# A change to a kernel

A Trainium2 kernel in Tile for eight cores. Each change is traced through the code before it is run; then its result is given, and at the end why.

## The inputs

From the reference program:

~~~python
D_MODEL = 2048
BATCH = 1
SEQ = 256
DEPTH = 1
CHUNK = 64
N_META = 16
D_MIX = D_MODEL
ATTN_WIDTH = D_MIX // 2
N_DIFF_HEADS = 8
DIFF_HEAD_DIM = ATTN_WIDTH // (2 * N_DIFF_HEADS)
V_HEAD_DIM = 2 * DIFF_HEAD_DIM
ROT_DIM = DIFF_HEAD_DIM // 4
ROPE_THETA = 500000.0
Q_BLOCK = 128
SSD_WIDTH = D_MIX - ATTN_WIDTH
SSD_HEAD_DIM = 64
N_SSD_HEADS = SSD_WIDTH // SSD_HEAD_DIM
N_SSD_GROUPS = 2
HEADS_PER_GROUP = N_SSD_HEADS // N_SSD_GROUPS
D_STATE = 128
CONV_WIDTH = 4
CONV_DIM = SSD_WIDTH + 2 * N_SSD_GROUPS * D_STATE
D_FF = 5632
EPS = 1e-6
IN_PROJ_DIM = 3 * ATTN_WIDTH + SSD_WIDTH + CONV_DIM + N_SSD_HEADS
kernel_name = "hymba_diffattn_ssd_macaron_block"
_first_inputs = setup_float32
~~~

The reference program's inputs, by name, type and shape, before any split over the cores:

~~~text
x: bfloat16 [1, 256, 2048]
meta_tokens: bfloat16 [16, 2048]
ffn1_norm: bfloat16 [1, 2048]
ffn1_w_gate: bfloat16 [1, 2048, 5632]
ffn1_w_up: bfloat16 [1, 2048, 5632]
ffn1_w_down: bfloat16 [1, 5632, 2048]
mix_norm: bfloat16 [1, 2048]
w_in: bfloat16 [1, 2048, 5648]
q_norm: bfloat16 [1, 64]
k_norm: bfloat16 [1, 64]
lambda_q1: bfloat16 [1, 64]
lambda_k1: bfloat16 [1, 64]
lambda_q2: bfloat16 [1, 64]
lambda_k2: bfloat16 [1, 64]
attn_out_norm: bfloat16 [1, 128]
conv_w: bfloat16 [1, 4, 1536]
conv_b: bfloat16 [1, 1536]
dt_bias: bfloat16 [1, 16]
a_log: bfloat16 [1, 16]
d_skip: bfloat16 [1, 16]
ssd_norm: bfloat16 [1, 1024]
w_out: bfloat16 [1, 2048, 2048]
ffn2_norm: bfloat16 [1, 2048]
ffn2_w_gate: bfloat16 [1, 2048, 5632]
ffn2_w_up: bfloat16 [1, 2048, 5632]
ffn2_w_down: bfloat16 [1, 5632, 2048]
~~~

## The kernel

This version passes the check below. Parts that the changes do not touch are left out, as marked.

~~~python
from contextlib import ExitStack
import numpy as np
import ml_dtypes
from concourse import mybir
import concourse.bass as bass
F32 = mybir.dt.float32
BF = mybir.dt.bfloat16
AF = mybir.ActivationFunctionType
OP = mybir.AluOpType
AX = mybir.AxisListType
RG = [list(range(8))]
T = 272
NM = 16
TS = (0, 16, 144)
# ... lines 15 to 18 left out
def input_shard_spec():
    c = ("core_a", "core_b", "hbm")
    col = (None, None, c)
    return {
        "ffn1_w_gate": col, "ffn1_w_up": col, "ffn1_w_down": (None, c, None),
        "ffn2_w_gate": col, "ffn2_w_up": col, "ffn2_w_down": col,
        "w_out": col,
    }
def _consts():
    bf = ml_dtypes.bfloat16
    ident = np.eye(128, dtype=np.float32)
# ... lines 30 to 42 left out
    big = np.concatenate([ident, ct, -negm, blk, perm, am], axis=1).astype(bf)
# ... lines 44 to 62 left out
def _body(tc, nc, ins, outs):
# ... lines 64 to 66 left out
    TT = nc.vector.tensor_tensor
    TSc = nc.vector.tensor_scalar
    STT = nc.vector.scalar_tensor_tensor
    mm = nc.tensor.matmul
    with tc.sbuf_pool(name="wp", bufs=3) as wp, tc.sbuf_pool(name="cp", bufs=1) as cp, \
            tc.psum_pool(name="pp", bufs=8) as pp:
        fstack, mstack = ExitStack(), ExitStack()
        fp = fstack.enter_context(tc.sbuf_pool(name="fp", bufs=1))
        def ps(dt=F32):
            return pp.tile([128, 512] if dt == F32 else [128, 1024], dt, tag="ps", name="ps")
# ... lines 77 to 83 left out
        attall = cp.tile([128, 8, 256], BF, name="attall")
        ssdall = cp.tile([128, 8, 256], BF, name="ssdall")
        meta_sb = attall[0:16, :, :].rearrange("p r f -> p (r f)")
# ... lines 87 to 97 left out
        ident = big[:, 0:128]
# ... lines 99 to 106 left out
        def wdma(out, in_, cost, after=None):
# ... lines 108 to 119 left out
        def gu_parts(names):
            tiles = [wtile() for _ in names]
# ... lines 122 to 124 left out
        def load_d(name, after=None):
# ... lines 126 to 154 left out
        for i, n in enumerate(("dt_bias", "a_log", "d_skip")):
            nc.gpsimd.dma_start(out=hv[:, 2 * i:2 * i + 2],
                                in_=ins[n][0:1, bass.ds(pidg * 2, 2)].broadcast_to([128, 2]))
        lamv = cp.tile([128, 4, 64], BF, name="lamv")
        for i, n in enumerate(("lambda_q1", "lambda_k1", "lambda_q2", "lambda_k2")):
            nc.gpsimd.dma_start(out=lamv[:, i, :], in_=ins[n][0:1, :].broadcast_to([128, 64]))
# ... lines 161 to 172 left out
        for i, o in ((26, 1024), (30, 1088), (0, 1280), (4, 1344)):
            nc.gpsimd.dma_start(out=rows[i:i + 4, :].rearrange("p (h f) -> p h f", h=2),
                                in_=cw[:, bass.ds(grpg * 128 + o, 64)].unsqueeze(1).broadcast_to([4, 2, 64]))
# ... lines 176 to 178 left out
        for i, n in ((37, "q_norm"), (38, "k_norm")):
            nc.gpsimd.dma_start(out=rows[i:i + 1, :].rearrange("p (h f) -> p h f", h=2),
                                in_=ins[n][:, :].unsqueeze(1).broadcast_to([1, 2, 64]))
# ... lines 182 to 188 left out
        epsc = cp.tile([128, 1], F32, name="epsc")
        nc.vector.memset(epsc[:], EPS)
# ... lines 191 to 194 left out
        def warm(n, cols=512, p=None):
            p = ps() if p is None else p
            for _ in range(n):
                mm(p[:, 0:cols], lhsT=onesb[:], rhs=warmt[:, 0:cols], start=True, stop=True)
        ss = cp.tile([128, 3], F32, name="ss")
        nc.vector.memset(ss[:], 1.0)
        warm(5)
        ident32 = cp.tile([128, 128], F32, name="ident32")
        nc.vector.tensor_copy(out=ident32[:], in_=ident)
        ident2 = cp.tile([128, 128], F32, name="ident2")
        nc.gpsimd.tensor_scalar(out=ident2[:], in0=ident, scalar1=2.0, scalar2=None, op0=OP.mult)
        nc.scalar.preload_act_table_set("natural_log_exp_and_others")
        p = ps(BF)
        nc.tensor.transpose(p[:, 0:16], rows1[:], ident[0:16, 0:16])
        warm(3)
# ... lines 210 to 213 left out
        def build_xT(g, n, eng):
            p = ps(BF)
            pv = p[:].rearrange("p (a t) -> p a t", a=4)
            for i in range(n):
                sl = slice((g + i) * 128, (g + i + 1) * 128)
                for a in range(2):
                    nc.tensor.transpose(pv[:, i, a * 128:a * 128 + 128], x_sb[:, a, sl], ident)
            for i in range(n):
                if eng == 0:
                    TSc(out=xT[:, g + i, 16:T], in0=pv[:, i, :], scalar1=wf1[:, g + i:g + i + 1], scalar2=None, op0=OP.mult)
                else:
                    nc.scalar.activation(out=xT[:, g + i, 16:T], in_=pv[:, i, :], func=AF.Copy, scale=wf1[:, g + i:g + i + 1])
        build_xT(0, 2, 0)
        p = ps(BF)
        for i in range(2):
            nc.tensor.transpose(p[:, i * 128:i * 128 + 128], meta2[:, i * 128:i * 128 + 128], ident)
        for i in range(2):
            TT(out=xT[:].rearrange("p (g i) t -> p i g t", i=2)[:, i, :, 0:16],
               in0=p[:, i * 128:i * 128 + 128].rearrange("p (t g) -> p g t", g=8),
               in1=wf1[:].rearrange("p (g i) -> p i g", i=2)[:, i, :].unsqueeze(2).broadcast_to([128, 8, 16]), op=OP.mult)
        build_xT(2, 2, 1)
        build_xT(4, 2, 0)
        build_xT(6, 2, 1)
        def bcast_rows(r, n, out_sb, owns):
            dg = cp.tile([128, 3, 128], F32, tag="dg", name="dg", bufs=2)
            TT(out=dg[:, 0:n, :], in0=ident32[:].unsqueeze(1).broadcast_to([128, n, 128]),
               in1=r[:, 0:n].unsqueeze(2).broadcast_to([128, n, 128]), op=OP.mult)
            p = ps()
            for i, (a, b) in enumerate(owns):
                mm(p[:, a:b], lhsT=onesf[:], rhs=dg[:, i, 0:b - a], start=True, stop=True)
            nc.vector.tensor_copy(out=out_sb, in_=p[:, 0:owns[-1][1]])
        BX, BZ, BK, BQ, BV, BBC = range(6)
        BB, BC = 6, 7
        h0 = cp.tile([128, 2, T], F32, name="h0")
        colv = cp.tile([128, 64], F32, name="colv")
        def col(i):
            return colv[:, i:i + 1]
        dgc = cp.tile([128, 4, 128], BF, name="dgc")
        dgb = cp.tile([128, 3, 128], BF, name="dgb")
        idd = cp.tile([128, 64], BF, name="idd")
        dg2 = cp.tile([128, 16, 64], BF, name="dg2")
# ... lines 255 to 260 stand in the diff
        bcp = cp.tile([128, T], BF, name="bcp")
        vtok = cp.tile([128, 3, 128], BF, name="vtok")
        xdt = cp.tile([128, 3, 2, 64], BF, name="xdt")
        def prep_pe():
            p = ps(BF)
            nc.tensor.transpose(p[:, 0:64], rows[:], ident[0:64, 0:64])
            nc.vector.tensor_copy(out=colv[:], in_=p[:, 0:64])
            p = ps(BF)
            pv = p[:, 0:2 * T].rearrange("p (a t) -> p a t", a=2)
            for i in range(2):
                sl = slice(i * 128, i * 128 + 128)
                nc.tensor.transpose(pv[:, i, 0:16], mo[:, sl], ident[0:16, 0:16])
                nc.tensor.transpose(pv[:, i, 16:144], xo[:, 0, sl], ident)
                nc.tensor.transpose(pv[:, i, 144:272], xo[:, 1, sl], ident)
            nc.vector.tensor_copy(out=h0[:], in_=pv)
        aexp = cp.tile([128, 2], F32, name="aexp")
        sca = cp.tile([128, 4], F32, name="sca")
        def prep_lam():
            nc.vector.tensor_copy(out=hvf[:], in_=hv[:])
            lt = cp.tile([128, 2, 64], F32, name="lt")
            lv = lamv[:].rearrange("p (a b) d -> p a b d", b=2)
            TT(out=lt[:], in0=lv[:, :, 0, :], in1=lv[:, :, 1, :], op=OP.mult)
            nc.vector.tensor_reduce(out=ls[:], in_=lt[:], axis=AX.X, op=OP.add)
            nc.scalar.activation(out=aexp[:], in_=hvf[:, 2:4], func=AF.Exp)
            elam = cp.tile([128, 2], F32, name="elam")
            nc.scalar.activation(out=elam[:], in_=ls[:], func=AF.Exp)
            nlam = cp.tile([128, 1], F32, name="nlam")
            TT(out=nlam[:], in0=elam[:, 1:2], in1=elam[:, 0:1], op=OP.subtract)
            TSc(out=nlam[:], in0=nlam[:], scalar1=-0.2, scalar2=None, op0=OP.add)
            lab = cp.tile([128, 1], F32, name="lab")
            STT(out=lab[:], in0=nlam[:], scalar=-1.0, in1=nlam[:], op0=OP.mult, op1=OP.max)
            TSc(out=lab[:], in0=lab[:], scalar1=1.0, scalar2=None, op0=OP.max)
            nc.vector.reciprocal(out=sca[:, 0:1], in_=lab[:])
            TT(out=sca[:, 1:2], in0=sca[:, 0:1], in1=nlam[:], op=OP.mult)
            TSc(out=lab[:], in0=sca[:, 0:1], scalar1=sca[:, 0:1], scalar2=EPS, op0=OP.mult, op1=OP.mult)
            TSc(out=sca[:, 2:3], in0=lab[:], scalar1=1e-37, scalar2=None, op0=OP.max)
# ... lines 297 to 302 stand in the diff
                TSc(out=dgc[:, i, :], in0=ident, scalar1=col(22 + i), scalar2=0.5, op0=OP.mult, op1=OP.mult)
            for i in range(3):
                TSc(out=dgb[:, i, :], in0=ident, scalar1=col(34 + i), scalar2=0.5, op0=OP.mult, op1=OP.mult)
            TT(out=idd[:], in0=ident[:, 0:64], in1=ident[:, 64:128], op=OP.add)
            for n, i in enumerate((26, 30, 0, 4)):
                for j in range(4):
                    TSc(out=dg2[:, 4 * n + j, :], in0=idd[:], scalar1=col(i + j), scalar2=0.5, op0=OP.mult, op1=OP.mult)
            nc.vector.memset(xr[BX][:, 0:3], 0.0)
            nc.vector.memset(bcall[:, :, 0:3], 0.0)
            nc.vector.memset(vtok[:, 0, :], 0.0)
        def prep_tabs():
            for i, (b, sc) in enumerate(((BQ, 0.125), (BK, 1.0))):
                TSc(out=tabs[b][:, 0, :], in0=ctab, scalar1=col(37 + i), scalar2=sc, op0=OP.mult, op1=OP.mult)
                TSc(out=tabs[b][:, 1, :], in0=stab, scalar1=col(37 + i), scalar2=sc, op0=OP.mult, op1=OP.mult)
        def ffn_act(pg, pu, rbc, N, out, rows_=128, out2=None):
            gs = cp.tile([128, T], F32, tag="gs", name="gs", bufs=2)
            us = cp.tile([128, T], F32, tag="us", name="us", bufs=2)
            sg = gs
            R = rows_
            TT(out=gs[0:R, 0:N], in0=pg, in1=rbc[0:R, :], op=OP.mult)
            nc.scalar.activation(out=sg[0:R, 0:N], in_=gs[0:R, 0:N], func=AF.Silu)
            TT(out=us[0:R, 0:N], in0=pu, in1=(rbc[64:128, :] if R == 64 else rbc), op=OP.mult)
            TT(out=out, in0=sg[0:R, 0:N], in1=us[0:R, 0:N], op=OP.mult)
            if out2 is not None:
                TT(out=out2, in0=sg[0:R, 0:N], in1=us[0:R, 0:N], op=OP.mult)
        def bc(cc, sem, out, in_):
            return cc.remote_dma_broadcast_einops(out, in_, remote_sem=sem, repeat="R p f -> S p R f")
        def send_act(cc, j, N, act, aall, ahalf):
            if j < 5:
                bc(cc, cc.sems[j], aall[:, j, :, 0:N], act[:, j, 0:N])
            else:
                bc(cc, cc.sems[5], ahalf[0:64, 1:9, 0:N], act[0:64, 5, 0:N])
                bc(cc, cc.sems[6], ahalf[64:128, 0:8, 0:N], act[0:64, 5, 0:N])
        def wait_act(cc, N, aall, ahalf):
            for j in range(5):
                cc.wait_inc(cc.sems[j], 16, acquire=[aall[:, j, :, 0:N]])
            cc.wait_inc(cc.sems[5], 16, acquire=[ahalf[0:64, 1:9, 0:N]])
            cc.wait_inc(cc.sems[6], 16, acquire=[ahalf[64:128, 0:8, 0:N]])
        def kof(aall, ahalf):
            return [(R * 5 + j, aall[:, j, R, :]) for j in range(5) for R in range(8)] + \
                   [(40 + s, ahalf[:, 2 * s + 1, :]) for s in range(4)]
# ... lines 344 to 349 left out
        TSc(out=stm[:], in0=ident32[0:2, 1:2], scalar1=-1.0, scalar2=None, op0=OP.mult)
        hsq = [cp.tile([128, T], BF, name="hsq%d" % i) for i in range(2)]
        def h_send(cc, sem, i, psum, half_w, base_w, scalar, base, h, N):
            last = STT(out=hpay[i][:, 0:N], in0=psum, scalar=half_w, in1=base_w, op0=OP.mult, op1=OP.add)
            bc(cc, sem, hall[i][:, :, 0:N], hpay[i][:, 0:N])
            def keep():
                STT(out=h, in0=psum, scalar=scalar, in1=base, op0=OP.mult, op1=OP.add)
                nc.scalar.activation(out=hsq[i][:, 0:N], in_=h, func=AF.Square)
            return last, keep
        def st_send(cc, sem, sqs, N, st, stall):
            p = ps()
# ... lines 361 to 363 left out
            copied = STT(out=st[:, 0:N], in0=sthi[:, 0:N], scalar=stm[:], in1=p[0:2, 0:N], op0=OP.mult, op1=OP.add)
            cc.remote_dma_broadcast_einops(stall[:, 0:N], st[:, 0:N], remote_sem=sem, repeat="R p f -> S (R p) f")
            return copied
        def rstd(out, in_, width):
            nc.scalar.activation(out=out, in_=in_, func=AF.Ln, scale=1.0 / width, bias=epsc[:])
            nc.scalar.activation(out=out, in_=out, func=AF.Exp, scale=-0.5)
        def st_rows(stall, N, width, out):
            p = ps()
            mm(p[:, 0:N], lhsT=onesb[0:16, :], rhs=stall[:, 0:N], start=True, stop=True)
            rstd(out, p[:, 0:N], width)
# ... lines 374 to 382 left out
        rbc2 = cp.tile([128, T], F32, name="rbc2")
        with tc.collective(replica_groups=RG, shared_outs=[parr[0][:], parr[1][:], hall[0][:], hall[1][:], hstall[:]], sems=5) as cc:
            pgu = [ps() for _ in range(6)]
            for kg in range(0, 16, 4):
                if kg == 12:
                    prep_lam()
                    nc.scalar.preload_act_table_set("silu_and_others")
                for i, w in enumerate((g1, u1)):
                    if kg == 4 and i == 1:
                        build_xT(8, 4, 0)
                        build_xT(12, 4, 1)
                        nc.scalar.activation(out=junk, in_=x_sb[:, 0, :], func=AF.Square, accum_out=ss[:, 1:2])
                        junk2 = part[0][:].rearrange("p d t -> p (d t)")[:, 0:2048]
                        STT(out=junk2, in0=x_sb[:, 1, :], scalar=1.0, in1=x_sb[:, 1, :], op0=OP.mult, op1=OP.mult, accum_out=ss[:, 2:3])
                        STT(out=junk2[0:16, :], in0=meta_sb, scalar=1.0, in1=meta_sb, op0=OP.mult, op1=OP.mult, accum_out=ss[0:16, 0:1])
                        r1 = cp.tile([128, 3], F32, name="r1")
                        nc.scalar.activation(out=r1[:], in_=ss[:], func=AF.Ln, scale=1.0 / 2048, bias=epsc[:])
                        nc.scalar.activation(out=r1[:], in_=r1[:], func=AF.Exp, scale=-0.5)
# ... lines 401 to 413 left out
            offs = {BQ: pid * 128, BK: pid * 128 + 1024, BV: pid * 128 + 2048, BZ: pid * 128 + 3072,
# ... lines 415 to 419 left out
            for half in range(2):
# ... lines 421 to 424 left out
                for b in ((BK, BZ, BQ, BV, BX, BBC) if half == 0 else (BK, BQ, BBC, BV, BX, BZ)):
# ... lines 426 to 428 left out
            for j in range(3, 5):
                pg, pu = ps(), ps()
# ... lines 431 to 434 left out
                if j == 3:
                    prep_pe()
                    prep_rest()
                    TSc(out=wsc[:, 0:2], in0=colv[:, 16:18], scalar1=0.5, scalar2=None, op0=OP.mult)
                    for i in range(2):
                        TSc(out=h0w[:, i, :], in0=h0[:, i, :], scalar1=col(16 + i), scalar2=None, op0=OP.mult)
            pg = ps()
# ... lines 442 to 445 left out
            def main(t):
                p = ps()
# ... lines 448 to 450 left out
            def tails(t, pair):
# ... lines 452 to 455 left out
                nc.scalar.activation(out=part[ch][:, d + 4, :], in_=pair[1][:, 0:T], func=AF.Copy)
            def a2a(ch):
                cc.remote_dma_broadcast_einops(parr[ch][:], part[ch][:], remote_sem=cc.sems[ch], rearrange="R p S f -> S p R f")
                cc.wait_inc(cc.sems[ch], 16, acquire=[parr[ch][:]])
            def total(ch):
                pd = ps()
                for R in range(8):
                    mm(pd[:, 0:T], lhsT=ident, rhs=parr[ch][:, R, :], start=(R == 0), stop=(R == 7))
                h_send(cc, cc.sems[2 + ch], ch, pd[:, 0:T], wsc[:, ch:ch + 1], h0w[:, ch, :], 0.5, h0[:, ch, :], h1[:, ch, :], T)[1]()
                cc.wait_inc(cc.sems[2 + ch], 16, acquire=[hall[ch][:]])
            nc.scalar.preload_act_table_set("natural_log_exp_and_others")
# ... lines 467 to 482 left out
            mp = mstack.enter_context(tc.sbuf_pool(name="mp", bufs=1, reuse_waits="tile"))
            tp = mp
            c0 = {b: (16 if b in (BQ, BZ) else 0) for b in range(6)}
            pin, pofs = {}, {}
            for b in (BX, BBC, BZ, BK, BV):
                pin[b], pofs[b] = ps(), 0
            pin[BQ], pofs[BQ] = pin[BZ], 256
            wid = {b: T - c0[b] for b in range(6)}
            def pv_(b):
                return pin[b][:, pofs[b]:pofs[b] + wid[b]]
            def w_blk(half, b, lo=0, hi=8):
                if b == BBC:
                    for R in range(lo, hi):
                        o = R % 2 * 64
                        mm(pin[b][o:o + 64, 0:T], lhsT=win[:, 2 * R + half, b * 128:b * 128 + 64], rhs=hall[half][:, R, :],
                           start=(half == 0 and R < 2), stop=(half == 1 and R >= 6))
                    return
                for R in range(lo, hi):
                    mm(pv_(b), lhsT=win[:, 2 * R + half, b * 128:b * 128 + 128], rhs=hall[half][:, R, c0[b]:T],
                       start=(half == 0 and R == 0 and b != BQ), stop=(half == 1 and R == 7), skip_group_check=(b in (BQ, BZ)))
            for b in (BK, BZ, BQ, BV, BX, BBC):
                if b == BV:
                    total(1)
                w_blk(0, b, 0, 3)
                if b == BX:
                    hcopy = st_send(cc, cc.sems[4], [q[:] for q in hsq], T, hst, hstall)
                    cc.wait_inc(cc.sems[4], 16, acquire=[hstall[:]])
                w_blk(0, b, 3, 8)
            wout = cp.tile([128, 16, 256], BF, name="wout")
            wov = ins["w_out"][0].rearrange("(k p) f -> p k f", p=128)
            (g2, u2), gus = gu_parts(("ffn2_w_gate", "ffn2_w_up"))
            def gu2_load(half, after=None, lo=0):
                for rg in range(lo, 8 if half or lo else 6, 2):
                    for v, s in zip((g2, u2), gus):
                        vv = v.rearrange("p (r h) f -> p h r f", h=2)
                        sv = s.rearrange("p (r h) f -> p h r f", h=2)
                        wdma(vv[:, half, rg:rg + 2, :], sv[:, half, rg:rg + 2, :], 1.1, after)
        xc = {}
        with tc.collective(replica_groups=RG, shared_outs=[attall[:], ssdall[:], sstall[:], bcall[:, :, 3:]], sems=4) as cc:
            w_blk(1, BK)
            misc = ps()
            rcol = tp.tile([128, 3], F32, name="rcol")
            mm(misc[:, 0:T], lhsT=onesb[0:16, :], rhs=hstall[:], start=True, stop=True, skip_group_check=True)
            for c in range(3):
# ... lines 527 to 532 stand in the diff
                for half in range(2):
# ... lines 534 to 542 stand in the diff
                qs[b] = tp.tile([128, T], F32, name="qs%d" % b)
# ... lines 544 to 563 stand in the diff
                wdma(wout[:, kk:kk + 4, :], wov[:, kk:kk + 4, :], 0.8, sent_bc)
            gu2_load(0)
            pnq = {}
            for b in (BK, BQ):
                a0 = c0[b]
                rq[b] = tp.tile([128, T], F32, name="rq%d" % b)
                qk[b] = tp.tile([128, T], BF, name="qk%d" % b)
                pnq[b] = (ps(), ps())
            def norm_sq(b):
                mm(pnq[b][0][:, c0[b]:T], lhsT=blk, rhs=sq[b][:, c0[b]:T], start=True, stop=True)
            def norm_rope(b):
                a0 = c0[b]
                mm(pnq[b][1][:, a0:T], lhsT=perm, rhs=v_[b][:, a0:T], start=True, stop=False)
                mm(pnq[b][1][:, a0:T], lhsT=ident, rhs=u_[b][:, a0:T], start=False, stop=True)
            def norm_dve(b):
                a0 = c0[b]
# ... lines 580 to 600 stand in the diff
            GT(out=dtt[:], in0=dtt[:], in1=dtl[:], op=OP.add)
            dtm = tp.tile([128, 3, 2], F32, name="dtm")
            GT(out=dtm[:].rearrange("p a b -> p (a b)"), in0=dtt[:], in1=valid, op=OP.mult)
            da = tp.tile([128, 3, 2], F32, name="da")
            GT(out=da[:], in0=dtm[:], in1=aexp[:].unsqueeze(1).broadcast_to([128, 3, 2]), op=OP.mult)
            dhl = tp.tile([128, 2, 6], BF, name="dhl")
            daf = da[:].rearrange("p a b -> p (a b)")
            nc.gpsimd.tensor_copy(out=dhl[:, 0, :], in_=daf)
            GT(out=dhl[:, 1, :], in0=daf, in1=dhl[:, 0, :], op=OP.subtract)
            bcg = tp.tile([128, 2, 1, 2, T + 3], BF, name="bcg")
            for i in range(2):
# ... lines 612 to 625 stand in the diff
                nk = 144 if qt == 0 else 272
                for s in range(2):
                    mx[qt, s] = tp.tile([128, 1], F32, name="mx%d%d" % (qt, s))
                    nc.vector.tensor_reduce(out=mx[qt, s][:], in_=scs[qt][s], axis=AX.X, op=OP.max, negate=True)
                    E[qt, s] = tp.tile([128, T], F32, name="E%d%d" % (qt, s))
# ... lines 631 to 638 stand in the diff
                for h in range(2):
                    mm(misc[:, 320 + 2 * c:322 + 2 * c], lhsT=(trim if c == 0 else ct[:, 0:128]), rhs=dhl[:, h, 2 * c:2 * c + 2],
                       start=(c == 0 and h == 0), stop=(h == 1), skip_group_check=True)
            acol = tp.tile([128, 6], F32, name="acol")
            nc.vector.tensor_copy(out=acol[:], in_=misc[:, 320:326])
            p = ps(BF)
            pv = p[:, 0:384].rearrange("p (a t) -> p a t", a=3)
            for c in range(3):
                nc.tensor.transpose(pv[:, c, :], vs[:, TS[c]:TS[c] + 128], ident)
            nc.scalar.activation(out=vtok[0:16, 0, :], in_=pv[0:16, 0, :], func=AF.Copy)
            nc.scalar.activation(out=vtok[:, 1:3, :], in_=pv[:, 1:3, :], func=AF.Copy)
            parow = {}
            mt = [tp.tile([128, 640], BF, name="mt%d" % h) for h in range(2)]
            dec = [tp.tile([128, 640], BF, name="dec%d" % h) for h in range(2)]
            def rows_cs(h):
                p = ps()
                parow[h] = p
                for hl in range(2):
                    mm(p[:, 0:384], lhsT=dhl[:, hl, 2 + h:3 + h].broadcast_to([128, 128]), rhs=ct, start=(hl == 0), stop=False,
                       skip_group_check=True)
                for off in (128, 384):
                    for hl in range(2):
                        mm(p[:, off:off + 128], lhsT=dhl[:, hl, 4 + h:5 + h].broadcast_to([128, 128]), rhs=ct[:, 0:128], start=False,
                           stop=False, skip_group_check=True)
                for off in (256, 384):
                    mm(p[:, off:off + 128], lhsT=ident, rhs=posm, start=False, stop=(off == 384), skip_group_check=True)
            def decays(h):
                for c, src, dst, w in ((0, 0, 0, 256), (1, 128, 256, 256), (2, 384, 512, 128)):
                    nc.scalar.activation(out=dec[h][:, dst:dst + w], in_=parow[h][:, src:src + w], func=AF.Exp, scale=-1.0,
                                         bias=acol[:, 2 * c + h:2 * c + h + 1])
            def weights(qt):
                nk = 144 if qt == 0 else 272
                l = tp.tile([128, 2], F32, tag="l", name="l", bufs=2)
                for s in range(2):
                    nc.vector.reciprocal(out=l[:, s:s + 1], in_=sm[qt, s][:])
                TT(out=l[:], in0=l[:], in1=sca[:, 0:2], op=OP.mult)
                TSc(out=E[qt, 1][:, 0:nk], in0=E[qt, 1][:, 0:nk], scalar1=l[:, 1:2], scalar2=None, op0=OP.mult)
                w = tp.tile([128, T], BF, tag="wat", name="wat", bufs=2)
                STT(out=w[:, 0:nk], in0=E[qt, 0][:, 0:nk], scalar=l[:, 0:1], in1=E[qt, 1][:, 0:nk], op0=OP.mult, op1=OP.add)
                wat[qt] = w
            th = {}
            def conv(i, b):
                p = ps()
                mm(p[:, 0:T], lhsT=dgb[:, i, :], rhs=onesb[:, 0:1].broadcast_to([128, T]), start=True, stop=False, skip_group_check=True)
                for j in range(4):
                    if b == BX:
                        mm(p[:, 0:T], lhsT=dgc[:, j, :], rhs=xr[b][:, j:j + T], start=False, stop=(j == 3), skip_group_check=True)
                        continue
                    for r in range(2):
                        mm(p[r * 64:r * 64 + 64, 0:T], lhsT=dg2[:, 8 * i - 8 + 4 * r + j, :],
                           rhs=bcg[:, i - 1, 0, r, j:j + T], start=False, stop=(j == 3), skip_group_check=True)
                th[b] = (tp.tile([128, T], F32, name="th%d" % b), p)
                nc.scalar.activation(out=th[b][0][:], in_=p[:, 0:T], func=AF.Tanh)
            def silu_end(b):
                xc[b] = tp.tile([128, T], BF, name="xc%d" % b)
                STT(out=xc[b][:], in0=th[b][0][:], scalar=1.0, in1=th[b][1][:, 0:T], op0=OP.add, op1=OP.mult)
            rows_cs(0)
            weights(0)
            conv(0, BX)
            decays(0)
            conv(1, BB)
            conv(2, BC)
            weights(1)
            silu_end(BX)
            silu_end(BB)
            silu_end(BC)
            rows_cs(1)
            decays(1)
            for qt in range(2):
                p = ps(BF)
                pv = p[:, 0:384].rearrange("p (a t) -> p a t", a=3)
                nkt = 2 + qt
# ... lines 711 to 716 stand in the diff
            po = [ps(), ps()]
            for qt in range(2):
                for c in range(2 + qt):
                    mm(po[qt][:, 0:128], lhsT=wT[:, c, qt * 128:qt * 128 + 128], rhs=vtok[:, c, :], start=(c == 0), stop=(c == 1 + qt))
            px = ps(BF)
# ... lines 722 to 783 stand in the diff
            h2 = cp.tile([128, 2, 256], F32, name="h2")
            tr = mp.tile([128, 2, 256], F32, name="tr")
            trw = mp.tile([128, 2, 256], F32, name="trw")
            sd = mp.tile([128, 2, 256], F32, name="sd")
            pat = [ps(), ps()]
            for ot in range(2):
                for R in range(8):
                    mm(pat[ot][:, 0:256], lhsT=wout[:, R, ot * 128:ot * 128 + 128], rhs=attall[:, R, :], start=(R == 0), stop=(R == 7))
                if ot == 0:
                    gu2_load(0, st_send(cc, cc.sems[1], [ysq[:]], 256, sst, sstall), 6)
                TT(out=tr[:, ot, :], in0=pat[ot][:, 0:256], in1=h1[:, ot, 16:T], op=OP.add)
                nc.scalar.activation(out=trw[:, ot, :], in_=tr[:, ot, :], func=AF.Copy, scale=col(18 + ot))
            cc.wait_inc(cc.sems[0], 16, acquire=[ssdall[:]])
            cc.wait_inc(cc.sems[1], 16, acquire=[sstall[:]])
        psd = [ps(), ps()]
        pb = [ps() for _ in range(4)]
        def acc(j, i):
            n = 2 * j + i
            return pb[n // 2][:, (n % 2) * 256:(n % 2) * 256 + 256]
        def gu_pass(half, j):
            for i, w in enumerate((g2, u2)):
                for R in range(8):
                    k = 2 * R + half
                    mm(acc(j, i), lhsT=w[:, k, j * 128:j * 128 + 128], rhs=hall[half][:, R, 0:256],
                       start=(half == 0 and R == 0 and i == 0), stop=(half == 1 and R == 7 and i == 1), skip_group_check=True)
        def gu_half(half):
            for R in range(8):
                k = 2 * R + half
                for i, w in enumerate((g2, u2)):
                    mm(pb[5][i * 64:i * 64 + 64, 0:256], lhsT=w[:, k, 640:704], rhs=hall[half][:, R, 0:256],
                       start=(half == 0 and R == 0), stop=(half == 1 and R == 7))
        with tc.collective(replica_groups=RG, shared_outs=[hall[0][:], hall[1][:], hstall[:]], sems=3) as cc:
            st_rows(sstall, 256, 1024, rbc3[:])
            for ot in range(2):
                for R in range(8):
                    mm(psd[ot][:, 0:256], lhsT=wout[:, 8 + R, ot * 128:ot * 128 + 128], rhs=ssdall[:, R, :], start=(R == 0), stop=(R == 7))
            keeps = []
            for ot in range(2):
                TT(out=sd[:, ot, :], in0=psd[ot][:, 0:256], in1=rbc3[:], op=OP.mult)
                sent, keep = h_send(cc, cc.sems[ot], ot, sd[:, ot, :], col(18 + ot), trw[:, ot, :], 1.0, tr[:, ot, :], h2[:, ot, :], 256)
                keeps.append(keep)
                cc.wait_inc(cc.sems[ot], 16, acquire=[hall[ot][:, :, 0:256]])
            for keep in keeps:
                keep()
            warm(9, 512, pb[3])
# ... lines 829 to 832 left out
            f2 = fstack.enter_context(tc.sbuf_pool(name="f2", bufs=1, reuse_waits="tile"))
# ... lines 834 to 839 left out
            pb += [ps(), ps()]
            gu_pass(0, 1)
            st_send(cc, cc.sems[2], [q[:, 0:256] for q in hsq], 256, hst, hstall)
            cc.wait_inc(cc.sems[2], 16, acquire=[hstall[:, 0:256]])
# ... lines 844 to 847 left out
            nc.scalar.preload_act_table_set("silu_and_others")
        with tc.collective(replica_groups=RG, shared_outs=[aall[:], ahalf[:], fin[:]], sems=10) as cc:
# ... lines 850 to 859 left out
            def finish(sem, a, lo, hi):
                bc(cc, sem, fin[lo:hi, a, :, :], fino[lo:hi, a, :])
                cc.wait_inc(sem, 16, acquire=[fin[lo:hi, a, :, :]])
                nc.sync.dma_start(out=outs[0][0][a * 128 + lo:a * 128 + hi, :], in_=fin[lo:hi, a, :, :].rearrange("p r f -> p (r f)"))
            pd = ps()
            for ot in range(2):
                mm(pd[:, ot * 128:ot * 128 + 128], lhsT=h2[:, ot, 0:128], rhs=ident2[:], start=(ot == 0), stop=False, skip_group_check=True)
            pq = [[ps(), ps()] for _ in range(2)]
            for q in range(2):
                for f in range(2):
                    mm(pq[q][f][f * 64:f * 64 + 64, 0:128], lhsT=h2[:, f, 128 + q * 64:192 + q * 64], rhs=ident2[:], start=True, stop=False,
                       skip_group_check=True)
            for n, (wi, ak) in enumerate(kord):
                mm(pd[:, 0:256], lhsT=ak[:, 0:128], rhs=d2[:, wi, :], start=False, stop=(n == 43), skip_group_check=True)
            TSc(out=fino[:, 0, :], in0=pd[:, 0:256], scalar1=0.5, scalar2=None, op0=OP.mult)
            finish(cc.sems[7], 0, 0, 128)
            for q in range(2):
                lo, hi = q * 64, q * 64 + 64
                for n, (wi, ak) in enumerate(kord):
                    for f in range(2):
                        mm(pq[q][f][f * 64:f * 64 + 64, 0:128], lhsT=ak[:, 128 + lo:128 + hi], rhs=d2[:, wi, f * 128:f * 128 + 128],
                           start=False, stop=(n == 43), skip_group_check=True)
                TSc(out=fino[lo:hi, 1, 0:128], in0=pq[q][0][0:64, 0:128], scalar1=0.5, scalar2=None, op0=OP.mult)
                nc.scalar.activation(out=fino[lo:hi, 1, 128:256], in_=pq[q][1][64:128, 0:128], func=AF.Copy, scale=0.5)
                finish(cc.sems[8 + q], 1, lo, hi)
        fstack.close()
~~~

## The check

Each version is built for the chip and then run in the instruction-level simulator with its race detector on. The run must end, and the outputs must be finite and agree with the reference within bounds. A version can fail by a data race, a semaphore race, a deadlock, NaN or inf, wrong values, a read of memory that it has not written, or a refusal by the build. The simulator fills memory that was never written with NaN and refuses most reads of bytes that still belong to an earlier tile. Tile gives a tile its slot at its first write; tiles of one tag take their slots in the order in which the code first writes them, while other ready work may be reordered; a deadlock over slots is found when the kernel is built.

## Change 1, to the kernel above

~~~diff
--- before.py
+++ after.py
@@ -255,6 +255,7 @@
         hvf = cp.tile([128, 6], F32, name="hvf")
         ls = cp.tile([128, 2], F32, name="ls")
         dsk = cp.tile([128, 1], F32, name="dsk")
+        anw = cp.tile([128, 1], F32, name="anw")
         tabs = {BQ: cp.tile([128, 2, T], F32, name="tcsq"), BK: cp.tile([128, 2, T], F32, name="tcsk")}
         xr = {b: cp.tile([128, T + 3], BF, name="xr%d" % b) for b in (BX,)}
         bcall = cp.tile([128, 8, T + 3], BF, name="bcall")
@@ -297,6 +298,7 @@
             TSc(out=lab[:], in0=sca[:, 0:1], scalar1=1.8446743e19, scalar2=None, op0=OP.mult)
             TT(out=sca[:, 3:4], in0=lab[:], in1=lab[:], op=OP.mult)
         def prep_rest():
+            TSc(out=anw[:], in0=col(20), scalar1=0.8, scalar2=None, op0=OP.mult)
             nc.vector.tensor_copy(out=dsk[0:64, :], in_=hvf[0:64, 4:5])
             nc.vector.tensor_copy(out=dsk[64:128, :], in_=hvf[64:128, 5:6])
             for i in range(4):
@@ -527,6 +529,7 @@
                 mm(misc[:, 300 + c:301 + c], lhsT=hstall[:, TS[c]:TS[c] + 128], rhs=onesb[0:16, 0:1], start=False, stop=True,
                    skip_group_check=True)
             rstd(rbc2[:], misc[:, 0:T], 2048)
+            rstd(rcol[:], misc[:, 300:303], 2048)
             w_blk(1, BQ)
             w_blk(1, BBC)
             def dt_raw(c):
@@ -534,9 +537,6 @@
                     for R in range(8):
                         mm(misc[:, 310 + 2 * c:312 + 2 * c], lhsT=hall[half][:, R, TS[c]:TS[c] + 128], rhs=wdt[:, 2 * R + half, :],
                            start=False, stop=(half == 1 and R == 7), skip_group_check=True)
-            dt_raw(0)
-            dt_raw(1)
-            dt_raw(2)
             qs, sq, rq, u_, v_, qk = ({} for _ in range(6))
             for b in (BK, BQ):
                 a0 = c0[b]
@@ -544,20 +544,12 @@
                 TT(out=qs[b][:, a0:T], in0=pv_(b), in1=rbc2[:, a0:T], op=OP.mult)
                 sq[b] = tp.tile([128, T], BF, name="sq%d" % b)
                 nc.scalar.activation(out=sq[b][:, a0:T], in_=qs[b][:, a0:T], func=AF.Square)
-                if b == BK:
-                    rstd(rcol[:], misc[:, 300:303], 2048)
                 u_[b] = tp.tile([128, T], BF, name="u%d" % b)
                 nc.gpsimd.tensor_tensor(out=u_[b][:, a0:T], in0=qs[b][:, a0:T], in1=tabs[b][:, 0, a0:T], op=OP.mult)
                 v_[b] = tp.tile([128, T], BF, name="v%d" % b)
                 TT(out=v_[b][:, a0:T], in0=qs[b][:, a0:T], in1=tabs[b][:, 1, a0:T], op=OP.mult)
             sent_bc = TT(out=bcp[:], in0=pin[BBC][:, 0:T], in1=rbc2[:], op=OP.mult)
             bc(cc, cc.sems[3], bcall[:, :, 3:], bcp[:])
-            dtr = tp.tile([128, 3, 2], F32, name="dtr")
-            TT(out=dtr[:], in0=misc[:, 310:316].rearrange("p (a b) -> p a b", b=2), in1=rcol[:].unsqueeze(2).broadcast_to([128, 3, 2]), op=OP.mult)
-            TT(out=dtr[:], in0=dtr[:], in1=hvf[:, 0:2].unsqueeze(1).broadcast_to([128, 3, 2]), op=OP.add)
-            dtf = dtr[:].rearrange("p a b -> p (a b)")
-            dta = tp.tile([128, 6], F32, name="dta")
-            STT(out=dta[:], in0=dtf, scalar=-1.0, in1=dtf, op0=OP.mult, op1=OP.max)
             cc.wait_inc(cc.sems[3], 16, acquire=[bcall[:, :, 3:]])
             budget[0] = 4.5
             for kk in (8, 12, 0, 4):
@@ -580,21 +572,32 @@
                 TT(out=qk[b][:, a0:T], in0=pnq[b][1][:, a0:T], in1=rq[b][:, a0:T], op=OP.mult)
             dte = tp.tile([128, 6], F32, name="dte")
             dtl = tp.tile([128, 6], F32, name="dtl")
+            dt_raw(0)
             norm_sq(BK)
             norm_rope(BK)
             nc.scalar.activation(out=rq[BK][:], in_=pnq[BK][0][:, 0:T], func=AF.Ln, bias=epsc[:])
             nc.scalar.activation(out=rq[BK][:], in_=rq[BK][:], func=AF.Exp, scale=-0.5)
+            dt_raw(1)
             norm_sq(BQ)
-            w_blk(1, BV, 0, 3)
+            dt_raw(2)
+            w_blk(1, BV, 0, 2)
             norm_rope(BQ)
-            w_blk(1, BV, 3, 8)
+            w_blk(1, BV, 2, 8)
+            nc.scalar.activation(out=rq[BQ][:, 16:T], in_=pnq[BQ][0][:, 16:T], func=AF.Ln, bias=epsc[:])
+            nc.scalar.activation(out=rq[BQ][:, 16:T], in_=rq[BQ][:, 16:T], func=AF.Exp, scale=-0.5)
+            dtr = tp.tile([128, 3, 2], F32, name="dtr")
+            TT(out=dtr[:], in0=misc[:, 310:316].rearrange("p (a b) -> p a b", b=2), in1=rcol[:].unsqueeze(2).broadcast_to([128, 3, 2]), op=OP.mult)
+            TT(out=dtr[:], in0=dtr[:], in1=hvf[:, 0:2].unsqueeze(1).broadcast_to([128, 3, 2]), op=OP.add)
+            dtf = dtr[:].rearrange("p a b -> p (a b)")
+            dta = tp.tile([128, 6], F32, name="dta")
+            STT(out=dta[:], in0=dtf, scalar=-1.0, in1=dtf, op0=OP.mult, op1=OP.max)
             nc.scalar.activation(out=dte[:], in_=dta[:], func=AF.Exp, scale=-1.0)
-            nc.scalar.activation(out=rq[BQ][:, 16:T], in_=pnq[BQ][0][:, 16:T], func=AF.Ln, bias=epsc[:])
             nc.scalar.activation(out=dtl[:], in_=dte[:], func=AF.Ln, bias=1.0)
-            nc.scalar.activation(out=rq[BQ][:, 16:T], in_=rq[BQ][:, 16:T], func=AF.Exp, scale=-0.5)
             nc.scalar.preload_act_table_set("exp_and_others")
             norm_dve(BK)
             norm_dve(BQ)
+            vs = tp.tile([128, T], BF, name="vs")
+            TT(out=vs[:], in0=pv_(BV), in1=rbc2[:], op=OP.mult)
             GT = nc.gpsimd.tensor_tensor
             dtt = tp.tile([128, 6], F32, name="dtt")
             nc.gpsimd.tensor_scalar(out=dtt[:], in0=dtf, scalar1=0.0, scalar2=None, op0=OP.max)
@@ -612,14 +615,14 @@
                 nc.gpsimd.tensor_copy(out=bcg[:, i], in_=bcall[:, 4 * i:4 * i + 4, :].rearrange("p (g r) t -> p g r t", g=2)[:, bass.ds(grpg, 1), :, :])
             wT = tp.tile([128, 3, 256], BF, name="wT")
             wat, scs, mx, E, sm = {}, {}, {}, {}, {}
-            pss = [ps(), ps()]
-            scs[0] = [p[:, 0:144] for p in pss]
-            scs[1] = [p[:, 144:416] for p in pss]
+            pss = [ps() for _ in range(3)]
+            scs[0] = [pss[0][:, 0:144], pss[0][:, 144:288]]
+            scs[1] = [pss[1][:, 0:272], pss[2][:, 0:272]]
             for qt in range(2):
                 nk = 144 if qt == 0 else 272
                 for s in range(2):
                     mm(scs[qt][s], lhsT=qk[BQ][s * 64:s * 64 + 64, TS[qt + 1]:TS[qt + 1] + 128],
-                       rhs=qk[BK][s * 64:s * 64 + 64, 0:nk], start=(qt == 0), stop=False, skip_group_check=True)
+                       rhs=qk[BK][s * 64:s * 64 + 64, 0:nk], start=(qt == 1 or s == 0), stop=False, skip_group_check=True)
                 for s in range(2):
                     mm(scs[qt][s][:, nk - 64:nk], lhsT=ident, rhs=am, start=False, stop=True, skip_group_check=True)
             for qt in range(2):
@@ -631,8 +634,6 @@
                     sm[qt, s] = tp.tile([128, 1], F32, name="sm%d%d" % (qt, s))
                     nc.scalar.activation(out=E[qt, s][:, 0:nk], in_=scs[qt][s], func=AF.Exp, bias=mx[qt, s][:],
                                          accum_out=sm[qt, s][:])
-            vs = tp.tile([128, T], BF, name="vs")
-            TT(out=vs[:], in0=pv_(BV), in1=rbc2[:], op=OP.mult)
             w_blk(1, BX)
             TT(out=xr[BX][:, 3:], in0=pv_(BX), in1=rbc2[:], op=OP.mult)
             for c in range(3):
@@ -711,6 +712,13 @@
                 for c in range(nkt):
                     nc.tensor.transpose(pv[:, c, :], wat[qt][:, TS[c]:TS[c] + 128], ident)
                 nc.vector.tensor_copy(out=wT[:, 0:nkt, qt * 128:qt * 128 + 128], in_=pv[:, 0:nkt, :])
+            gt = tp.tile([128, 640], BF, name="gt")
+            pg_ = ps()
+            for o, c, a, b in ((0, 0, 16, T), (256, 1, 144, T), (384, 1, 16, 144)):
+                mm(pg_[:, o:o + b - a], lhsT=xc[BB][:, TS[c]:TS[c] + 128], rhs=xc[BC][:, a:b], start=(o == 0), stop=(o == 384),
+                   skip_group_check=True)
+            pg2 = ps()
+            mm(pg2[:, 0:128], lhsT=xc[BB][:, TS[2]:TS[2] + 128], rhs=xc[BC][:, 144:T], start=True, stop=True)
             os_ = tp.tile([128, 2], F32, name="os")
             ob = tp.tile([128, 2, 128], BF, name="ob")
             oj = tp.tile([128, 128], F32, name="oj")
@@ -722,62 +730,50 @@
             pv = px[:, 0:384].rearrange("p (a t) -> p a t", a=3)
             for c in range(3):
                 nc.tensor.transpose(pv[:, c, :], xc[BX][:, TS[c]:TS[c] + 128], ident)
-            nc.scalar.activation(out=oj[:], in_=po[0][:, 0:128], func=AF.Square, accum_out=os_[:, 0:1])
-            nc.vector.tensor_copy(out=ob[:, 1, :], in_=po[1][:, 0:128])
-            nc.scalar.activation(out=oj[:], in_=po[1][:, 0:128], func=AF.Square, accum_out=os_[:, 1:2])
-            nc.vector.tensor_copy(out=ob[:, 0, :], in_=po[0][:, 0:128])
-            gt = tp.tile([128, 640], BF, name="gt")
-            pg_ = ps()
-            for o, c, a, b in ((0, 0, 16, T), (256, 1, 144, T), (384, 1, 16, 144)):
-                mm(pg_[:, o:o + b - a], lhsT=xc[BB][:, TS[c]:TS[c] + 128], rhs=xc[BC][:, a:b], start=(o == 0), stop=(o == 384),
-                   skip_group_check=True)
-            pg2 = ps()
-            mm(pg2[:, 0:128], lhsT=xc[BB][:, TS[2]:TS[2] + 128], rhs=xc[BC][:, 144:T], start=True, stop=True)
+            TT(out=xdt[:], in0=px[:, 0:384].rearrange("p (a h f) -> p a h f", a=3, h=2),
+               in1=dtm[:].unsqueeze(3).broadcast_to([128, 3, 2, 64]), op=OP.mult)
             w_blk(1, BZ)
             zs = tp.tile([128, 256], F32, name="zs")
+            nc.scalar.activation(out=gt[:, 0:512], in_=pg_[:, 0:512], func=AF.Copy)
+            nc.scalar.activation(out=gt[:, 512:640], in_=pg2[:, 0:128], func=AF.Copy)
+            nc.scalar.activation(out=oj[:], in_=po[0][:, 0:128], func=AF.Square, accum_out=os_[:, 0:1])
+            nc.scalar.activation(out=oj[:], in_=po[1][:, 0:128], func=AF.Square, accum_out=os_[:, 1:2])
+            TT(out=mt[0][:], in0=dec[0][:], in1=gt[:], op=OP.mult)
             ov = tp.tile([128, 2], F32, name="ov")
             TSc(out=ov[:], in0=os_[:], scalar1=1.0 / 128, scalar2=sca[:, 2:3], op0=OP.mult, op1=OP.add)
+            gk = tp.tile([128, 2], F32, name="gk")
+            nc.gpsimd.tensor_scalar(out=gk[:], in0=os_[:], scalar1=sca[:, 3:4], scalar2=None, op0=OP.is_le)
             orr = tp.tile([128, 2], F32, name="orr")
             nc.gpsimd.tensor_tensor(out=orr[:], in0=ov[:], in1=mhalf[:, 0:2], op=OP.pow)
-            gk = tp.tile([128, 2], F32, name="gk")
-            TSc(out=gk[:], in0=os_[:], scalar1=sca[:, 3:4], scalar2=None, op0=OP.is_le)
-            nc.scalar.activation(out=gt[:, 0:512], in_=pg_[:, 0:512], func=AF.Copy)
-            nc.scalar.activation(out=gt[:, 512:640], in_=pg2[:, 0:128], func=AF.Copy)
-            TT(out=xdt[:], in0=px[:, 0:384].rearrange("p (a h f) -> p a h f", a=3, h=2),
-               in1=dtm[:].unsqueeze(3).broadcast_to([128, 3, 2, 64]), op=OP.mult)
-            TT(out=mt[0][:], in0=dec[0][:], in1=gt[:], op=OP.mult)
-            atp = tp.tile([128, 256], BF, name="atp")
-            pt = ps()
-            for qt in range(2):
-                dgo = tp.tile([128, 128], BF, tag="dgo", name="dgo", bufs=2)
-                TSc(out=dgo[:], in0=ident, scalar1=orr[:, qt:qt + 1], scalar2=gk[:, qt:qt + 1], op0=OP.mult, op1=OP.mult)
-                mm(pt[:, qt * 128:qt * 128 + 128], lhsT=ob[:, qt, :], rhs=dgo[:], start=(qt == 0), stop=True, skip_group_check=True)
+            TT(out=mt[1][:], in0=dec[1][:], in1=gt[:], op=OP.mult)
             STT(out=zs[:], in0=pv_(BZ), scalar=0.5, in1=rbc2[:, 16:T], op0=OP.mult, op1=OP.mult)
             zg = tp.tile([128, 256], F32, name="zg")
             nc.scalar.activation(out=zg[:], in_=zs[:], func=AF.Tanh)
+            atp = tp.tile([128, 256], BF, name="atp")
+            pt = ps(BF)
+            for qt in range(2):
+                TSc(out=ob[:, qt, :], in0=po[qt][:, 0:128], scalar1=orr[:, qt:qt + 1], scalar2=gk[:, qt:qt + 1], op0=OP.mult, op1=OP.mult)
             STT(out=zg[:], in0=zg[:], scalar=1.0, in1=zs[:], op0=OP.add, op1=OP.mult)
-            zgw = tp.tile([128, 256], F32, name="zgw")
-            nc.gpsimd.tensor_scalar(out=zgw[:], in0=zg[:], scalar1=col(21), scalar2=None, op0=OP.mult)
-            nc.scalar.preload_act_table_set("natural_log_exp_and_others")
-            TSc(out=atp[:], in0=pt[:, 0:256], scalar1=col(20), scalar2=0.8, op0=OP.mult, op1=OP.mult)
-            bc(cc, cc.sems[2], attall[:], atp[:])
-            TT(out=mt[1][:], in0=dec[1][:], in1=gt[:], op=OP.mult)
-            pwarm = ps()
-            warm(4, 512, pwarm)
             py = ps()
             for h in range(2):
                 for o, c, a, b in ((0, 0, 0, 256), (256, 1, 128, 256), (384, 1, 0, 128), (512, 2, 128, 256)):
                     mm(py[h * 64:h * 64 + 64, a:b], lhsT=xdt[:, c, h, :], rhs=mt[h][:, o:o + b - a], start=(o == 0), stop=(o == 512),
                        skip_group_check=True)
+            for qt in range(2):
+                nc.tensor.transpose(pt[:, qt * 128:qt * 128 + 128], ob[:, qt, :], ident)
+            nc.scalar.activation(out=atp[:], in_=pt[:, 0:256], func=AF.Copy, scale=anw[:])
+            bc(cc, cc.sems[2], attall[:], atp[:])
+            pwarm = ps()
+            warm(6, 512, pwarm)
             yg = tp.tile([128, 256], F32, name="yg")
             STT(out=yg[:], in0=xc[BX][:, 16:T], scalar=dsk[:], in1=py[:, 0:256], op0=OP.mult, op1=OP.add)
             ssp = tp.tile([128, 256], BF, name="ssp")
-            TT(out=ssp[:], in0=yg[:], in1=zgw[:], op=OP.mult)
+            STT(out=ssp[:], in0=yg[:], scalar=col(21), in1=zg[:], op0=OP.mult, op1=OP.mult)
             bc(cc, cc.sems[0], ssdall[:], ssp[:])
             TT(out=yg[:], in0=yg[:], in1=zg[:], op=OP.mult)
             ysq = tp.tile([128, 256], BF, name="ysq")
             nc.scalar.activation(out=ysq[:], in_=yg[:], func=AF.Square)
-            warm(5, 512, pwarm)
+            nc.scalar.preload_act_table_set("natural_log_exp_and_others")
             cc.wait_inc(cc.sems[2], 16, acquire=[attall[:]])
             rbc3 = cp.tile([128, 256], F32, name="rbc3")
             rbc4 = cp.tile([128, 256], F32, name="rbc4")
~~~

### Trace

1. The hunks, in order.
 - New `anw` [128,1] F32 in `cp`, written in `prep_rest` from `col(20)`.
 - `rstd(rcol…)` moves up, directly behind the `rbc2` one. It reads `misc` 300:303.
 - `dt_raw(0..2)` move down among the norm matmuls and write `misc` 310:316. The `dtr`/`dta` chain moves down with them.
 - The BV split changes from 3/8 to 2/8. The `rq[BQ]` Ln/Exp pair moves ahead of `dte`. `vs` moves up.
 - `pss` grows from 2 to 3 `ps` tiles. `scs[0]` becomes two column ranges of `pss[0]`, and `scs[1]` takes `pss[1]` and `pss[2]`. The start flag becomes `qt == 1 or s == 0`.
 - `gt`, `pg_` and `pg2` move up. `ob` is now scaled from `po` and then transposed into `pt = ps(BF)`. `dgo` and `zgw` go. `gk` moves to GpSimd. `atp` moves to ScalarE with `scale=anw[:]`. Warm counts change.

2. `anw`: who writes `colv` first? `prep_pe()` holds `nc.vector.tensor_copy(out=colv[:], in_=p[:, 0:64])` and is called directly before `prep_rest()`. `col(20)` is therefore written. `anw` is 4 bytes per partition, and an F32 [128,1] pointer is a legal ACTIVATE scale. This closes.

3. `misc` bits: does `dt_raw` still find clear bits? The `start=True` matmul into `misc[:, 0:T]` clears the whole bank and sets columns 0:272. The 300+c matmuls set 300:303. Columns 310:316 are first touched by `dt_raw(0)` with `start=False` at half 0, R=0, which overwrites, and the following 15 matmuls add. No later `start=True` touches `misc` before `dtr` reads it; the 320:326 group starts with `start=(c == 0 and h == 0)`, and comes after.

4. That `start=True` at 320 clears bits, not data. `dtr`'s read of 310:316 stands earlier in the code and Tile orders the same-bank pair. `rcol` is written from 300:303 before `dtr` multiplies by it. `dtf` and `dta` are defined before `dte`, `dtt` and `STT` use them. This closes with the names in order.

5. `vs` early: are BV's sums complete? `w_blk(1, BV, 0, 2)` covers R=0,1 and `w_blk(1, BV, 2, 8)` covers R=2..7, with stop at R=7. All eight precede `TT(out=vs[:], in0=pv_(BV)…)`. Its readers, the `vs` transposes, come later. Fine.

6. Slots of tag `ps`, 8 buffers. When `pnq[BQ]` is written, the live tiles are BZ (shared with BQ), BV, BX, `misc` and four `pnq`, which makes 8. BK and BBC have been released by `qs[BK]` and `bcp`. Do three `pss` fit next? The `rq` Ln activations and `norm_dve` end the four `pnq` and `vs` ends BV, none of which depends on a `pss`. Five slots come free and three are taken: BZ, BX, `misc` and three `pss` make 6. Later, the vtok tile, `parow[0]` and the three conv tiles need five; BX goes after `xr`, `misc` after `acol`, and the `pss` after the exponentials. No wait cycle appears.

7. The score matmuls, by hand. The old lists gave s its own bank: `scs[0] = [p[:, 0:144] for p in pss]`, and `scs[1]` columns 144:416 of the same two tiles. So s=0 always wrote bank A and s=1 bank B. The new ones are `scs[0] = [pss[0][:, 0:144], pss[0][:, 144:288]]`.
 - qt=0, s=0: `lhsT=qk[BQ][0:64, 16:144]`, `rhs=qk[BK][0:64, 0:144]`, K=64 on partitions 0–63, row tile 0, output `pss[0]` bytes 0–575 on all 128 partitions, start true.
 - qt=0, s=1: partitions 64–127, row tile 64, output `pss[0]` bytes 576–1151, start false.
 - qt=1, s=0 and s=1: row tiles 0 and 64, into `pss[1]` and `pss[2]`, bytes 0–1087, start true in each.

8. First question on these: are the values right in order? s=0's start clears the bank's bits in all four quadrants. Columns 144:288 then have clear bits, so s=1 overwrites. The `am` matmuls add at 80:144 and 224:288, with bits set there. The numbers agree if the two matmuls run one after the other.

9. Second question: does anything keep the two qt=0 matmuls apart? They are neighbours on TensorE, they use disjoint row groups (0–63 and 64–127), and they write one bank on all four quadrants. The Trainium skill's TensorE page says that matmuls in different row tiles run concurrently, with starts about 4 ns apart. Its PSUM page says that different row tiles cannot access one bank at the same time, that software must keep them apart, and that two such writes into one bank × quadrant raise the collision error, or give silently wrong sums at very small widths. Each is 144 columns wide here, well above the 4 columns at which the error was measured.

10. Could Tile's bank tracking order the pair? Tile gives two TensorE instructions queue order only, which suffices except across row tiles; each row tile is to have its own PSUM tile. Queue order does not stop the overlap, and the diff puts no instruction between s=0 and s=1. The start/stop flags and `skip_group_check` add no wait. This place therefore stays open as a fault: two unordered writes into one PSUM bank.

11. Are there other shared banks of this kind in the change? `py` uses output partitions 0–63 and 64–127 with K=128: column tiles, which may share a bank. `pg_`, `pt` and the `am` matmuls use K=128, all row groups, so they overlap either row tile and cannot run beside it. qt=1's pair sits in separate banks. Only `pss[0]` is affected.

12. The output stage. `ob[:, qt, :]` in BF is `po[qt]` times `orr` and `gk`, with one PSUM tensor input and two F32 SBUF pointers, which is legal for VectorE. Both transposes are BF into a BF tile, 256 unit-step elements, pairs aligned. Formerly `ob.T @ dgo` scaled each token the same way; `anw` carries the 0.8 and `col(20)`. GpSimd's `gk` reads only SBUF (`os_`, `sca`). `ssp` now takes `col(21)` directly, equal to the former `zgw` product. `po` is still held until `ob` is written, with `py` not depending on `pt`; the live count is at most `BZ`, `po` ×2, `pg_`, `pg2`, `px`. This closes.

13. Weighing. Moves, names, slots and arithmetic close. What remains is step 9: the adjacent qt=0 score matmuls, from row tiles 0 and 64, write bank `pss[0]` with nothing between them. It is met on every schedule, as the pair is issued back to back, and before any value could go wrong. The forecast is a PSUM bank conflict reported by the race detector; the doubt is only whether the detector models row tiles.

Verdict before the run: it fails with a data race (chance of passing: 14 in 100).

### Result

The version failed with a data race.

~~~text
concourse.bass_interp.WorkerRaceCondition: Worker process crashed during simulation: 1 (exit code 1), 2 (exit code 1), 3 (exit code 1), 4 (exit code 1), 5 (exit code 1), 6 (exit code 1), 7 (exit code 1), 8 (exit code 1)
Worker 1 raised bass_rust.PsumBankConflict: PSUM bank conflict (core 0): PE WRITE(ps_1068) and the earlier PE WRITE(ps_1068) both use PSUM bank 1, partitions 0-31, and nothing orders them: the earlier instruction is PE instruction #993 and engine PE is only synchronized with PE instructions through #979. PSUM collision: two Tensor Engine matmuls from different row tiles (stationary operands at SBUF partitions 0 and 64, tiling mode 64x128) write the same PSUM bank quadrant (partitions 0-127 and 0-127) without ordering. The PE array runs different row tiles of one tiling mode concurrently; on tr [cut]
Prior Instruction I-1071 :  PE Matmult out=[dt.float32@ps_1068_set:[[512, 128], [1, 144]]] in=[dt.bfloat16@qk2_967_set:[[272, 64], [1, 144]], dt.bfloat16@qk3_971_set+16:[[272, 64], [1, 128]]] start_tensor_calc=True stop_tensor_calc=False tile_size=(64, 128) tile_position=(0, 0) ldweights=False  layer=timed_kernel
Current Instruction I-1072 :  PE Matmult out=[dt.float32@ps_1068_set+144:[[512, 128], [1, 144]]] in=[dt.bfloat16@qk2_967_set+17408:[[272, 64], [1, 144]], dt.bfloat16@qk3_971_set+17424:[[272, 64], [1, 128]]] start_tensor_calc=False stop_tensor_calc=False tile_size=(64, 128) tile_position=(64, 0) ldweights=False  layer=timed_kernel
Prior Instruction Traceback:
File "kernel.py", line 62, in kernel
_body(tc, nc, ins, outs)
File "kernel.py", line 624, in _body
mm(scs[qt][s], lhsT=qk[BQ][s * 64:s * 64 + 64, TS[qt + 1]:TS[qt + 1] + 128],
~~~

## Trying a fix

Steps 9 and 10 found it: I-1071 (row tile 0) and I-1072 (row tile 64) write `ps_1068`, at columns 0 and 144, which is `pss[0]`; the message is cut after this. Each qt=0 score needs its own bank, as qt=1 has; a fourth tile supplies it.

~~~diff
--- before.py
+++ after.py
@@ -616,12 +616,12 @@
             wT = tp.tile([128, 3, 256], BF, name="wT")
             wat, scs, mx, E, sm = {}, {}, {}, {}, {}
-            pss = [ps() for _ in range(3)]
-            scs[0] = [pss[0][:, 0:144], pss[0][:, 144:288]]
-            scs[1] = [pss[1][:, 0:272], pss[2][:, 0:272]]
+            pss = [ps() for _ in range(4)]
+            scs[0] = [pss[0][:, 0:144], pss[1][:, 0:144]]
+            scs[1] = [pss[2][:, 0:272], pss[3][:, 0:272]]
             for qt in range(2):
                 nk = 144 if qt == 0 else 272
                 for s in range(2):
                     mm(scs[qt][s], lhsT=qk[BQ][s * 64:s * 64 + 64, TS[qt + 1]:TS[qt + 1] + 128],
-                       rhs=qk[BK][s * 64:s * 64 + 64, 0:nk], start=(qt == 1 or s == 0), stop=False, skip_group_check=True)
+                       rhs=qk[BK][s * 64:s * 64 + 64, 0:nk], start=True, stop=False, skip_group_check=True)
                 for s in range(2):
                     mm(scs[qt][s][:, nk - 64:nk], lhsT=ident, rhs=am, start=False, stop=True, skip_group_check=True)
~~~

Four score matmuls now open four different banks, so no pair of row tiles shares one, and each start clears only its own bank. The new risk is slots: BZ, BX, `misc` and four scores make 7 of 8, the vtok tile makes 8. Then `parow[0]` and the conv tiles wait for `xr`, `acol` and the exponentials, none of which needs them. A second fault behind the race remains possible, but the other moves closed in the trace. Chance of passing: 88 in 100.

The patched version passed the check.

The pass confirms that the four score tiles fit the eight `ps` slots without a deadlock and that the check finds no second fault behind the first; the patched version was not run on a chip. The patch cures the fault by separate banks and puts no ordering between the two score matmuls, though the fourth tile can make later `ps` tiles wait for a slot. It gives up the packing of the two qt=0 scores into one bank, costs one slot, and keeps qt=0 and qt=1 in separate banks, with the change's other moves.

## Why change 1 failed

The Trainium skill's PSUM page decides it: different row tiles may not write one bank × quadrant at the same time, and queue order on TensorE does not keep them apart. Before the change `scs[0] = [p[:, 0:144] for p in pss]` gave each s its own tile, hence its own bank. A chip would be harmed too: that page reports the collision error at four or more fp32 columns per matmul, and these have 144.

The trace in hindsight. The forecast was right. Steps 7 to 10 decided it.

Step 12 is false in its count: "the live count is at most `BZ`, `po` ×2, `pg_`, `pg2`, `px`" gives 6, but `parow[1]` may still be unread by `decays(1)` when `px` is written, and the list leaves out `py`, `pt` and `pwarm`. The conclusion survives. The matmuls into `py` need `xdt` and `mt[0]`, so `px`, `pg_` and `pg2` have been read before those run. `pt` takes its slot only at its first transpose, which stands after both writes of `ob` and after the matmuls into `py`. BZ's tile is read by `zs`, which needs neither `py` nor `pt`. No wait over slots closes on itself: the patched version has the same stage and passes.

Step 3 is loose where it says that columns 310:316 are first touched by `dt_raw(0)`: that call writes 310:312 only, `dt_raw(1)` writes 312:314 and `dt_raw(2)` writes 314:316, each overwriting first and then adding 15 times, so its conclusion holds.

The result settles the doubt of step 13: the detector does model row tiles. Step 6's slot reasoning is supported for the patched version, which takes four score tiles and passes.

To carry over. When a change packs several matmul outputs into one PSUM tile, compare the start partitions of their operands: matmuls with K below 128 in different row tiles of one tiling mode must not write one bank × quadrant unless something beyond queue order keeps them apart, whatever their columns. A PSUM tile for each row tile is the plain way to ensure it.
